# A change to a kernel

A Trainium2 kernel in raw Bass. Each change is traced through the code before it is run; then its result is given, and at the end why.

## The inputs

From the reference program:

~~~python
D_MODEL = 1024
BATCH = 1
SEQ = 1024
DEPTH = 2
Q_BLOCK = 128
NEG_INF = -1e30
MLA_HEADS = 8
MLA_Q_LORA = 256
MLA_KV_LORA = 128
MLA_NOPE_DIM = 64
MLA_ROPE_DIM = 32
MLA_V_DIM = 64
MLA_QK_DIM = MLA_NOPE_DIM + MLA_ROPE_DIM
ROPE_THETA = 10000.0
CONV_CHANNELS = 512
CONV_WIDTH = 31
MIX0_IN = MLA_Q_LORA + MLA_KV_LORA + MLA_ROPE_DIM + 2 * CONV_CHANNELS
MIX0_OUT = MLA_HEADS * MLA_V_DIM + CONV_CHANNELS
NSA_HEADS = 16
NSA_KV_GROUPS = 2
NSA_HEADS_PER_GROUP = NSA_HEADS // NSA_KV_GROUPS
NSA_HEAD_DIM = 64
NSA_KV_WIDTH = NSA_KV_GROUPS * NSA_HEAD_DIM
NSA_IN = NSA_HEADS * NSA_HEAD_DIM + 6 * NSA_KV_WIDTH + 3 * NSA_HEADS
CMP_BLOCK = 32
CMP_STRIDE = 16
CMP_HIDDEN = 128
SLC_BLOCK = 64
SLC_TOP_N = 8
WINDOW = 256
FORCE_SCORE = 1e4
MOE_GROUPS = 4
MOE_EXPERTS_PER_GROUP = 8
MOE_EXPERTS = MOE_GROUPS * MOE_EXPERTS_PER_GROUP
MOE_TOP_K = 2
MOE_HIDDEN = 256
MOE_ROW_BLOCK = 128
kernel_name = "hybrid_mla_conformer_nsa_hmoe"
~~~

The reference program's inputs, by name, type and shape:

~~~text
x: float32 [1, 1024, 1024]
positions: int32 [1, 1024]
norm_mix: float32 [2, 1024]
norm_ffn: float32 [2, 1024]
mix0_w_in: float32 [1, 1024, 1440]
mla_q_a_norm: float32 [1, 256]
mla_w_uq: float32 [1, 256, 768]
mla_kv_a_norm: float32 [1, 128]
mla_w_ukv: float32 [1, 128, 1024]
mla_q_norm: float32 [1, 96]
mla_k_norm: float32 [1, 96]
conv_dw_w: float32 [1, 31, 512]
conv_dw_b: float32 [1, 512]
conv_ln_g: float32 [1, 512]
conv_ln_b: float32 [1, 512]
mix0_w_out: float32 [1, 1024, 1024]
nsa_w_in: float32 [1, 1024, 1840]
nsa_q_norm: float32 [1, 64]
nsa_k_norm_cmp: float32 [1, 64]
nsa_k_norm_slc: float32 [1, 64]
nsa_k_norm_win: float32 [1, 64]
nsa_cmp_pe_k: float32 [1, 32, 64]
nsa_cmp_w1_k: float32 [1, 2048, 128]
nsa_cmp_w2_k: float32 [1, 128, 64]
nsa_cmp_pe_v: float32 [1, 32, 64]
nsa_cmp_w1_v: float32 [1, 2048, 128]
nsa_cmp_w2_v: float32 [1, 128, 64]
nsa_w_out: float32 [1, 1024, 1024]
moe_router_group: float32 [2, 1024, 4]
moe_router_group_b: float32 [2, 4]
moe_router_expert: float32 [2, 1024, 32]
moe_router_expert_b: float32 [2, 32]
moe_w_gate: float32 [2, 32, 1024, 256]
moe_w_up: float32 [2, 32, 1024, 256]
moe_w_down: float32 [2, 32, 256, 1024]
~~~

## The kernel

This version passes the check below. Parts that the changes do not touch are left out, as marked.

~~~python
from contextlib import ExitStack
import numpy as np
import concourse.bass as bass
from concourse import mybir
F32 = mybir.dt.float32
I32 = mybir.dt.int32
U32 = mybir.dt.uint32
ALU = mybir.AluOpType
ACT = mybir.ActivationFunctionType
X_AXIS = mybir.AxisListType.X
P = 128
SEQ = 1024
TILES = SEQ // P
# ... lines 14 to 16 left out
BANK = 512
# ... lines 18 to 27 left out
QK = NOPE + ROPE
# ... lines 29 to 47 left out
    def sem(self, name):
        s = self.stack.enter_context(self.nc.semaphore(f"{self.name}_{name}"))
        Phase.numbers.append(s.num)
        return s
# ... lines 52 to 54 left out
    for first, last in zip([n for n in numbers if n - 1 not in numbers], ends):
# ... lines 56 to 60 left out
        self.eng, self.sem, self.n = eng, sem, 0
    def link(self, ins):
        self.n += 1
        ins.then_inc(self.sem, 1)
        self.eng.wait_ge(self.sem, self.n)
def over(ap, shape):
    return ap.broadcast_to(list(shape))
SMALL_ROWS = TILES + 3 * (CONV // P) + LATENT // P
def load_first(sp, A, x_view, x_rows, x_here, gain, gain_here, taps_rows, small_rows, pos_rows, small_here, w_in, w_here):
# ... lines 70 to 79 left out
    for name in ("conv_dw_b", "conv_ln_g", "conv_ln_b", "mla_q_a_norm", "mla_kv_a_norm"):
        rows = A[name][0].rearrange("(c p) -> c p", p=P)
# ... lines 82 to 85 left out
def first_norm(nc, x_rows, x_here, gain, gain_here, ident, ones, h_cols, scratch, taps_rows, small_rows, pos_rows, small_here,
               taps, small_cols):
    with Phase(nc, "norm0") as ph:
# ... lines 89 to 101 left out
        with nc.Block() as block:
# ... lines 103 to 156 left out
            def _(dve):
# ... lines 158 to 162 left out
                def scale(t):
# ... lines 164 to 191 left out
PAD = TAPS - 1
PE_TAPS = 12
DVE_TAPS = TAPS - PE_TAPS
FIRST_TILES = CONV_TILES - 1
def conv_tap(dve, j, ct, gated, taps, bias, conv, tapped, done):
    to = conv[:, CONV_TILES, :] if j % 2 else conv[:, ct, :]
    shifted, w = gated[ct][:, j:j + SEQ], taps[:, ct, j:j + 1]
# ... lines 199 to 212 left out
def mix0_input(nc, h_cols, w_in, w_in_here, latents, lat_sum, conv, gated, taps, bias, pos, sin, cos, scratch, sig, ident, diag):
    HALVES = SEQ // BANK
    WIDTH = TILES * HALF
    with Phase(nc, "mix0in") as ph:
        freq = ph.sb("freq", [P, HALF])
        ang, turns, shifted = (scratch[:, i * WIDTH:(i + 1) * WIDTH].rearrange("p (t h) -> p t h", t=TILES) for i in range(3))
# ... lines 219 to 330 left out
def project_out(nc, name, layer, o_cols, w_view, x_rows, early_w, early_here, ident, logits, h_dram, x_kept, A, mask_room=None):
# ... lines 332 to 338 left out
    with Phase(nc, name) as ph:
# ... lines 340 to 362 left out
        with nc.Block() as block:
# ... lines 364 to 460 left out
            def _(dve):
# ... lines 462 to 476 left out
                def scale(t):
# ... lines 478 to 514 left out
def mla_inputs(nc, latents, lat_sum, q_cols, k_cols, v_rows, conv, gated, taps, conv_bias, conv_out_cols, ln_g, ln_b,
# ... lines 516 to 525 left out
    with Phase(nc, "mlain") as ph:
# ... lines 527 to 550 left out
        with nc.Block() as block:
# ... lines 552 to 646 left out
            def _(act):
                def scale_latent(t):
                    for p, (lo, hi) in enumerate(((0, Q_LORA), (Q_LORA, Q_LORA + KV_LORA))):
                        act.activation(latents[:, t, lo:hi], latents[:, t, lo:hi], ACT.Copy,
                                       scale=lat_rstd[:, p, t:t + 1]).then_inc(lat_ready, 1)
# ... lines 652 to 726 left out
            def _(dve):
# ... lines 728 to 737 left out
                def rotate(t):
# ... lines 739 to 741 left out
                    rows = qk[:, b]
                    dve.tensor_tensor(rows, rows, over(rstd[:, b, :].unsqueeze(2), (P, HEADS2, QK)), ALU.mult).then_inc(scaled, 1)
# ... lines 744 to 782 left out
                dve.tensor_scalar(lat_sum[:, 0, :], lat_sum[:, 0, :], 1.0 / Q_LORA, RMS_EPS, ALU.mult, ALU.add).then_inc(own, 1)
                dve.tensor_scalar(lat_sum[:, 1, :], lat_sum[:, 1, :], 1.0 / KV_LORA, RMS_EPS, ALU.mult, ALU.add).then_inc(own, 1)
                dve.wait_ge(own, 2)
                dve.reciprocal(lat_sum[:, :, :], lat_sum[:, :, :]).then_inc(own, 1)
# ... lines 787 to 818 left out
def attend(nc, name, steps, ident, loads=None, prepare=None, room=None):
    S = len(steps)
    BR = len(steps[0]["branches"])
    SUB = 2 * BR
    LAST = BR - 1
    AHEAD = 3 if BR == 1 else 4
    BUFS = AHEAD + 1
# ... lines 826 to 838 left out
    with Phase(nc, name) as ph:
# ... lines 840 to 843 left out
        top = ph.sb("top", [P, BUFS, SUB])
# ... lines 845 to 847 left out
        s_ps = [ph.ps(f"scores{h}", (P, 2 * BANK)) for h in range(2)]
        t_ps = [ph.ps(f"turn{i}") for i in range(TURNS)]
        o_ps = ph.ps("values")
        (scored, masked, bias_ready, exp_done, inv_ready, scaled, turned, copied_act, copied_dve, valued, added) = (
            ph.sem(n) for n in ("scored", "masked", "bias", "exp", "inv", "scaled", "turned", "copied_act",
# ... lines 853 to 858 left out
        def copy_group(eng, op, n, sem):
            s, r, lo, hi = flat[n]
            w = 2 * (hi - lo) * P
            eng.wait_ge(turned, n + 1)
            if n >= PT_BUFS:
                eng.wait_ge(valued, n - PT_BUFS + 1)
            op(turned_probs[n % PT_BUFS][:, 0:w], t_ps[n % TURNS][:, 0:w]).then_inc(sem, 1)
        with nc.Block() as block:
# ... lines 867 to 871 left out
            def _(pe):
# ... lines 873 to 877 left out
                def score(s, r):
# ... lines 879 to 888 left out
                    last.then_inc(scored, 1)
                def turn(n):
# ... lines 891 to 898 left out
                    last.then_inc(turned, 1)
                def value(n):
# ... lines 901 to 903 left out
                    if n == first[s] and s:
                        pe.wait_ge(added, s)
# ... lines 906 to 911 left out
                    last.then_inc(valued, 1)
# ... lines 913 to 964 left out
            def _(dve):
                def mask(s, i):
# ... lines 967 to 970 left out
                    dve.wait_ge(scored, BR * s + r + 1)
                    if s >= BUFS and i == 0:
                        dve.wait_ge(turned, first[s - BUFS + 1])
                    dve.tensor_tensor_reduce(part(s, r, h), scores_of(s, r, h), br["mask"], 1.0, -3e38, ALU.add, ALU.max,
                                             top[:, s % BUFS, i:i + 1]).then_inc(masked, 1)
                def biased(s, r):
                    dve.wait_ge(masked, SUB * s + 2 * (r + 1))
                    b, at = s % BUFS, slice(2 * r, 2 * r + 2)
                    if steps[s]["minus"] is None:
                        dve.tensor_scalar(bias[:, b, at], top[:, b, at], -steps[s]["scale"][0], None, ALU.mult).then_inc(bias_ready, 1)
                    else:
                        dve.tensor_tensor(bias[:, b, at], top[:, b, at], steps[s]["minus"], ALU.mult).then_inc(bias_ready, 1)
# ... lines 983 to 986 left out
                def add(s):
                    dve.wait_ge(valued, first[s + 1])
                    to = steps[s]["out"]
                    if steps[s]["add"]:
                        dve.tensor_tensor(to, o_ps[:, 0:P], to, ALU.add).then_inc(added, 1)
                    else:
                        dve.tensor_copy(to, o_ps[:, 0:P]).then_inc(added, 1)
# ... lines 994 to 1027 left out
def mla_attention(nc, q_cols, k_cols, v_rows, causal, o_cols, ident, rows_to_clear, loads):
    with Phase(nc, "mla") as ph:
        cleared = ph.sem("cleared")
        def clear_rows(sp, masked):
            for rows in rows_to_clear:
                for h in range(D // BANK):
                    sp.dma_start(rows[:, h * BANK:(h + 1) * BANK], causal[:, 0:BANK]).then_inc(cleared, 16)
            loads(sp, masked)
            sp.wait_ge(cleared, 16 * len(rows_to_clear) * (D // BANK))
        scale = QK ** -0.5
# ... lines 1038 to 1059 left out
CAP = P // 2
# ... lines 1061 to 1109 left out
def route(nc, name, logits, ident, ones, index, order, order_ready, gates, extra_end, turn_no,
          x_rows, y, loads):
    with Phase(nc, name) as ph:
# ... lines 1113 to 1171 left out
        (made, carry_made, own, exps_ready, exped, weighted, summed, ranked, token_hot_ready, gate_hot_ready, row_hot_ready, indexed) = (ph.sem(n) for n in (
            "made", "carry_made", "own", "exps_ready", "exped", "weighted", "summed", "ranked", "token_hot", "gate_hot", "row_hot", "indexed"))
        MADE = 11 + 2 * GROUPS
        with nc.Block() as block:
# ... lines 1176 to 1180 left out
            def _(pool):
# ... lines 1182 to 1205 left out
                pool.wait_ge(weighted, 1)
# ... lines 1207 to 1232 left out
            def _(act):
                act.wait_ge(exps_ready, 1)
                act.activation(parts[:, :, :], parts[:, :, :], ACT.Exp).then_inc(exped, 1)
                act.wait_ge(exps_ready, 2)
                act.activation(ratio[:, :], ratio[:, :], ACT.Exp).then_inc(exped, 1)
            @block.vector
            def _(dve):
# ... lines 1240 to 1270 left out
                dve.wait_ge(exped, 2)
# ... lines 1272 to 1276 left out
                dve.tensor_tensor(token_gates[:, 1, :], token_gates[:, 0, :], ratio[:, :], ALU.mult).then_inc(weighted, 1)
# ... lines 1278 to 1343 left out
def experts(nc, name, layer, w, w_here, ident, ones, index, order, order_ready, more, gates,
# ... lines 1345 to 1351 left out
    with Phase(nc, name) as ph:
# ... lines 1353 to 1360 left out
        own, more_ready = ph.sem("own"), ph.sem("more")
# ... lines 1362 to 1390 left out
        with nc.Block() as block:
# ... lines 1392 to 1451 left out
            def _(pe):
# ... lines 1453 to 1515 left out
                def down_pair(n):
                    y_taken(n)
                    for half in range(2):
                        for c in range(2):
                            for mine, s in enumerate(buffers(n)):
                                rows = slice(mine * CAP, (mine + 1) * CAP)
# ... lines 1522 to 1552 left out
            def _(act):
# ... lines 1554 to 1560 left out
                def weigh_y(n, b, gate):
                    act.wait_ge(down_done, n + (LEAD + 1))
                    act.activation(y[:, b, 0:BANK], y_ps[0][:, :], ACT.Copy, scale=gate).then_inc(y_act, 1)
# ... lines 1564 to 1656 left out
def take_unit(dve, source, pe_pair, cmp_pair, kind, half, copied):
    for g in range(KV_GROUPS):
        rows = slice(g * HD, (g + 1) * HD)
        for part in range(2):
# ... lines 1661 to 1664 left out
            dve.tensor_tensor(to.rearrange("p (n l) -> p n l", l=CMP_HALF), source[rows, skip:].rearrange("p (n l) -> p n l", l=CMP_HALF),
                              over(pe_pair[rows, kind, part, :].unsqueeze(1), (HD, n, CMP_HALF)), ALU.add).then_inc(copied, 1)
def second_norm(nc, x_rows, used, y_sent, gain_cols, gain_here, ident, h_cols, w_in, w_cmp_here,
                cmp_pair, pe_rows, pe_pair, pe_here, x_view, loads):
    HALF_TILES = TILES // 2
    with Phase(nc, "next") as ph:
# ... lines 1671 to 1678 left out
        whole, squared, own, mean_ready, rstd_ready, rows_ready, turned, copied, unit_done, unit_copied, pe_turned, pe_ready = (
            ph.sem(n) for n in ("whole", "squared", "own", "mean", "rstd", "rows", "turned", "copied", "unit_done", "unit_copied",
# ... lines 1681 to 1686 left out
        with nc.Block() as block:
# ... lines 1688 to 1697 left out
            def _(pe):
                def turn_rows(t):
                    pe.wait_ge(rows_ready, t + 1)
                    if t >= 3:
                        pe.wait_ge(copied, 2 * (t - 2))
# ... lines 1703 to 1705 left out
                    last.then_inc(turned, 1)
                def half_unit(kind, part):
                    if kind == 1 and part == 0:
                        pe.wait_ge(pe_ready, 1)
                    if kind == 0 and part == 0:
                        pe.wait_ge(w_cmp_here, 16)
                        pe.wait_ge(copied, 2 * HALF_TILES)
# ... lines 1713 to 1730 left out
                pe.wait_ge(copied, 2 * TILES)
                spin(pe, ident, turn[0], 22)
            @block.scalar
            def _(act):
# ... lines 1735 to 1739 left out
                def scale(t):
# ... lines 1741 to 1743 left out
                    if t >= 2:
                        act.wait_ge(turned, t - 1)
                    act.activation(h_rows[:, t % 2, :], x_rows[:, t, :], ACT.Copy, scale=rstd[:, t:t + 1]).then_inc(rows_ready, 1)
# ... lines 1747 to 1753 left out
            def _(dve):
                def statistic(t):
                    dve.wait_ge(squared, t + 1)
                    dve.tensor_scalar(mean[:, t:t + 1], total[:, t:t + 1], 1.0 / D, RMS_EPS, ALU.mult, ALU.add).then_inc(own, 1)
                    dve.wait_ge(own, t + 1)
                    dve.reciprocal(mean[:, t:t + 1], mean[:, t:t + 1]).then_inc(mean_ready, 1)
                def copy_tile(t):
                    dve.wait_ge(turned, t + 1)
                    if t == 0:
                        dve.wait_ge(gain_here, 16)
                    for half in range(2):
                        dve.tensor_tensor(columns(t, half), bank(t, half).rearrange("p (c n) -> p c n", c=4),
                                          over(gain_cols[:, 4 * half:4 * half + 4].unsqueeze(2), (P, 4, P)), ALU.mult
                                          ).then_inc(copied, 1)
# ... lines 1768 to 1781 left out
def moe(nc, layer, logits, more, ident, ones, h_dram, x_kept, y, spare_w, shared_w, pool_sems, A, load_next=None):
# ... lines 1783 to 1803 left out
NSA_HEADS = 16
PAIRS = NSA_HEADS // 2
KV_GROUPS = 2
GROUP_HEADS = NSA_HEADS // KV_GROUPS
HD = 64
# ... lines 1809 to 1815 left out
CMP_HALF = CMP_BLOCK // 2
N_CMP = (SEQ - CMP_BLOCK) // CMP_STRIDE + 1
# ... lines 1818 to 1822 left out
SLOPES = [float(np.float32(2.0 ** (-8.0 * (h + 1) / NSA_HEADS))) for h in range(NSA_HEADS)]
# ... lines 1824 to 1830 left out
    def link(self, ins):
        self.n += 1
        ins.then_inc(self.sem, 1)
        self.eng.wait_ge(self.sem, self.i * self.per_turn + self.n)
KC = Q_WIDTH
KS = Q_WIDTH + 2 * KV_WIDTH
def nsa_inputs(nc, h_cols, w_in, w_q_here, w_kv_here, q_cols, k_cols, v_rows, cmp_pair, pe_pair, w1, w2, cmp_gain, cmp_here, k_cmp_pair,
               v_cmp_pair, gates, head_gain, head_gain_here, ident):
    HEADS = NSA_HEADS + 2 * KV_GROUPS
# ... lines 1840 to 1843 left out
    with Phase(nc, "nsain") as ph:
        gain = ph.sb("gain", [P, NSA_HEADS, HD])
        rows = ph.sb("rows", [P, 2, HEADS, HD])
# ... lines 1847 to 1867 left out
        (gain_ready, cmp_done, cmp_copied, projected, copied, squared, reduced, own, rstd_ready, scaled,
         rows_ready, turned, out_act, out_dve) = (ph.sem(n) for n in (
             "gain", "cmp", "cmp_copied", "projected", "copied", "squared", "reduced", "own", "rstd",
             "scaled", "rows_ready", "turned", "out_act", "out_dve"))
        with nc.Block() as block:
            @block.gpsimd
            def _(pool):
                pool.wait_ge(hidden_done, 1)
                pool.memset(k_cmp_pair[:, :, :, :], 0.0).then_inc(zeroed, 1)
                pool.memset(v_cmp_pair[:, :, :, :], 0.0).then_inc(zeroed, 1)
            @block.tensor
            def _(pe):
# ... lines 1880 to 1889 left out
                def queries(t):
                    if t:
                        pe.wait_ge(copied, 4 * (t - 1) + 1)
# ... lines 1893 to 1896 left out
                def keys_and_gates(t):
                    if t:
                        pe.wait_ge(copied, 4 * (t - 1) + 3)
# ... lines 1900 to 1903 left out
                    if t:
                        pe.wait_ge(copied, 4 * t)
                    project(gate_ps[:, 0:NSA_IN - GATES], t, GATES, NSA_IN)
                def columns(t):
                    pe.wait_ge(rows_ready, 3 * t + 1)
                    for g in range(GR):
# ... lines 1910 to 1919 left out
                        last.then_inc(turned, 1)
# ... lines 1921 to 1958 left out
            def _(act):
                def take_squares(t, part):
                    if t:
                        act.wait_ge(reduced, 2 * (t - 1) + part + 1)
                    act.activation(square[:, PARTS[part], :], rows[:, t % 2, PARTS[part], :], ACT.Square).then_inc(squared, 1)
                def take_queries(t):
                    b = t % 2
                    act.wait_ge(projected, 4 * t + 2)
                    if t >= 2:
                        act.wait_ge(turned, GR * (t - 1))
                    act.activation(rows[:, b, 0:NSA_HEADS, :].rearrange("p h d -> p (h d)"), q_ps[:, :], ACT.Copy).then_inc(copied, 1)
                    act.wait_ge(copied, 4 * t + 1)
                    take_squares(t, 0)
                def take_keys_and_gates(t):
# ... lines 1973 to 1975 left out
                    act.activation(rows[:, b, NSA_HEADS:, :].rearrange("p (r h) d -> p r (h d)", r=2), kv[:, :, 0, :],
                                   ACT.Copy).then_inc(copied, 1)
                    act.activation(v_rows[:, t, :, :], kv[:, :, 1, :], ACT.Copy).then_inc(copied, 1)
                    act.wait_ge(copied, 4 * t + 2)
                    take_squares(t, 1)
                    act.wait_ge(projected, 4 * t + 4)
                    act.activation(gates[:, :, :, t].rearrange("p h r -> p r h"),
                                   gate_ps[:, 0:NSA_IN - GATES].rearrange("p (r h) -> p r h", r=BRANCHES),
                                   ACT.Copy).then_inc(copied, 1)
                def root(t, part):
                    act.wait_ge(own, 4 * t + 2 * (part + 1))
# ... lines 1987 to 1989 left out
                def columns(t):
                    for g in (0, 2):
                        act.wait_ge(turned, GR * t + g + 1)
                        act.activation(column_place(t, g), turn[g][:, :].rearrange("p (h n) -> p h n", h=4),
                                       ACT.Copy).then_inc(out_act, 1)
                def compress_sigmoid():
                    act.wait_ge(cubic_ready, 1)
                    act.activation(cube, cube, ACT.Sigmoid, scale=float(2 * np.sqrt(2 / np.pi))).then_inc(sig_ready, 1)
# ... lines 1998 to 2013 left out
            def _(dve):
                mine = Own(dve, own)
                def scale_gain():
                    dve.wait_ge(head_gain_here, 16 * 3)
                    for h in range(NSA_HEADS):
                        dve.tensor_scalar(gain[:, h, :], head_gain[:, 0, :], HD ** -0.5 / SLOPES[h], None, ALU.mult).then_inc(gain_ready, 1)
                def normalise(t, part):
# ... lines 2021 to 2025 left out
                    dve.tensor_reduce(total[:, heads], square[:, heads, :], X_AXIS, ALU.add).then_inc(reduced, 1)
# ... lines 2027 to 2033 left out
                def columns(t):
# ... lines 2035 to 2038 left out
                    dve.tensor_tensor(rows[:, b, 0:NSA_HEADS], rows[:, b, 0:NSA_HEADS], gain[:, :, :], ALU.mult).then_inc(rows_ready, 1)
                    normalise(t, 1)
                    for copy in range(2):
                        dve.tensor_tensor(twice[:, b, :, copy, :].rearrange("p (r g) d -> p r g d", r=2),
                                          rows[:, b, NSA_HEADS:].rearrange("p (r g) d -> p r g d", r=2),
                                          over(head_gain[:, 1:3, :].unsqueeze(2), (P, 2, KV_GROUPS, HD)), ALU.mult).then_inc(rows_ready, 1)
                    dve.wait_ge(turned, GR * t + 2)
# ... lines 2046 to 2066 left out
                def compress_scale(cmp_mine):
# ... lines 2068 to 2070 left out
                    for copy in range(2):
                        dve.tensor_tensor(twice_cmp[:, :, copy * HD:(copy + 1) * HD], k_groups, over(cmp_gain[:, :].unsqueeze(1), shape),
                                          ALU.mult).then_inc(keys_ready, 1)
                def compress_place():
                    dve.wait_ge(cmp_turned, 1)
                    for half in range(2):
                        part = slice(half * HD, (half + 1) * HD)
                        dve.tensor_copy(k_cmp_pair[part, :, half, 0:N_CMP], cmp_turn[part, :].rearrange(by_group, g=KV_GROUPS)[:, :, 0:N_CMP])
# ... lines 2079 to 2096 left out
def load_positions(eng, pe_rows, here, A):
    for k, kind in enumerate(("k", "v")):
        view = A[f"nsa_cmp_pe_{kind}"][0].rearrange("(h l) d -> l h d", h=2)
        for copy in range(2):
            eng.dma_start(pe_rows[:, k, :, copy * HD:(copy + 1) * HD], view).then_inc(here, 16)
COMPRESSION_LOADS = 7
def load_compression(eng, w1, w2, gain, here, A):
    for k, kind in enumerate(("k", "v")):
        w_view = A[f"nsa_cmp_w1_{kind}"][0].rearrange("(l d) n -> d l n", d=HD)
        for half in range(2):
            rows, ls = slice(half * HD, (half + 1) * HD), slice(half * CMP_HALF, (half + 1) * CMP_HALF)
            eng.dma_start(w1[rows, k], w_view[:, ls]).then_inc(here, 16)
# ... lines 2109 to 2114 left out
def small_masks(small):
    near_cmp, seen_cmp, fixed, free = (small[:, lo:lo + n] for lo, n in (
# ... lines 2117 to 2119 left out
    return near_cmp.rearrange(by_tile, t=TILES), seen_cmp, fixed.rearrange(by_tile, t=TILES), free.rearrange(by_tile, t=TILES)
class Masks:
    def __init__(self, ph, room, side, dram, A):
# ... lines 2123 to 2128 left out
        self.near_cmp, self.seen_cmp, self.fixed, self.free = small_masks(side[:, SLOPE_WIDTH:SLOPE_WIDTH + SMALL_WIDTH])
# ... lines 2130 to 2149 left out
    def distances(self, dve, t):
# ... lines 2151 to 2154 left out
        dve.tensor_scalar(self.near_cmp[:, t, :], self.key[:, ends][:, 0:N_CMP], self.query[:, t:t + 1], None,
# ... lines 2156 to 2165 left out
    def hide(self, pool):
        mine = Own(pool, self.pool_own)
# ... lines 2168 to 2170 left out
        for h in range(NSA_HEADS):
            pool.memset(self.slopes[:, h, 0:1], SLOPES[h])
            pool.memset(self.slopes[:, h, 1:2], -SLOPES[h])
# ... lines 2174 to 2178 left out
        mine.link(pool.memset(self.fixed[:, :, 0:1], FORCE_SCORE))
        pool.engine_nop().then_inc(self.fixed_set, 1)
        hide(self.seen_cmp, -(CMP_BLOCK - 1), [[-CMP_STRIDE, N_CMP]], 0.0)
        for t in range(TILES):
            pool.wait_ge(self.dist, 3 * (t + 1))
            at, width = causal_at(t), (t + 1) * P
            hide(self.near[:, at + width - P:at + width], 0, [[-1, P]], -BIG)
            first = max(t + 1 - WIN_BLOCKS, 0) * P
            hide(self.window[:, t, 0:width - first], t * P - first, [[-1, width - first]], -BIG)
            hide(self.window[:, t, 0:width - first], WINDOW - 1 - t * P + first, [[1, width - first]], -BIG, -1)
        hide(self.near_cmp, -(CMP_BLOCK - 1), [[P, TILES], [-CMP_STRIDE, N_CMP]], -BIG)
        pool.engine_nop().then_inc(self.pool_done, 1)
CHOSEN_EARLY = {5: (7, 3), 6: (6, 4)}
def leave_out(dve, g, t, near, chosen, left_out):
    at, n = causal_at(t), (t + 1) * P // SLC_BLOCK
    by_block = "p (j k) -> p j k"
    return dve.tensor_tensor(chosen[g][:, at:at + n * SLC_BLOCK].rearrange(by_block, j=n),
                             near[:, at:at + n * SLC_BLOCK].rearrange(by_block, j=n),
                             over(left_out[:, g, t, 0:n].unsqueeze(2), (P, n, SLC_BLOCK)), ALU.add)
def compressed(nc, q_cols, k_cmp_pair, v_cmp_pair, near_cmp, seen_cmp, fixed, free, slopes, small_here, near_here, gates, near, chosen,
               left_out, o_all, ident):
    W = N_CMP
# ... lines 2201 to 2206 stand in the diff
        p_gated = ph.sb("p_gated", [P, 2, TILES, 2, HD])
        p_cols = ph.sb("p_cols", [P, 2, TILES * P])
        p_sum = ph.sb("p_sum", [P, KV_GROUPS, TILES, PAD])
        top = ph.sb("top", [P, TILES, 2])
        bias = ph.sb("bias", [P, 2, TILES, 2])
        total = ph.sb("total", [P, 2, TILES, 2])
        weight = ph.sb("weight", [P, 2, TILES, 2])
        fours = ph.sb("fours", [P, TILES, PAD // 4])
        score = ph.sb("score", [P, TILES, N_SLC])
        best = ph.sb("best", [P, TILES, 8])
# ... lines 2217 to 2226 stand in the diff
                pool.memset(p_sum[:, :, :, :], 0.0).then_inc(cleared, 1)
                pool.memset(p_gated[:, :, :, :, :], 0.0).then_inc(cleared, 1)
                pool.wait_ge(cleared, 2)
                for i in range(PAIRS):
                    b, total_of = i % 2, p_sum[:, i // PER_GROUP_PAIRS, :, 1:W + 1]
                    pool.wait_ge(weighted, i + 1)
                    if i >= 2:
                        pool.wait_ge(turned, 2 * (i - 1))
                    pool.tensor_tensor(p_gated[:, b, :, :, 0:W], e[:, b, :, :, 0:W], over(weight[:, b].unsqueeze(3), SHAPE),
                                       ALU.mult).then_inc(gated, 1)
                    if i == PAIRS - 1:
                        break
                    pool.wait_ge(p_ready, i + 1)
                    for h in range(2):
                        if i or h:
                            pool.wait_ge(added, 2 * i + h)
# ... lines 2243 to 2254 stand in the diff
                    for half in range(2):
                        if i:
                            pe.wait_ge(copied, 2 * (i - 1) + half + 1)
                        for j in range(4):
                            last = pe.transpose(t_ps[half][:, j * P:(j + 1) * P],
                                                p_gated[:, i % 2, 4 * half + j, :, :].rearrange("p h w -> p (h w)"), ident[:, :])
                        last.then_inc(turned, 1)
                def values(i):
                    for half in range(2):
                        pe.wait_ge(copied, 2 * i + half + 1)
                        if i:
                            pe.wait_ge(out_ready, 2 * (i - 1) + half + 1)
                        pe.matmul(o_ps[half][:, :], v_cmp_pair[:, i // PER_GROUP_PAIRS].rearrange("p h d -> p (h d)"),
                                  p_cols[:, i % 2, half * BANK:(half + 1) * BANK], start=True, stop=True).then_inc(valued, 1)
                score_pair(0)
                score_pair(1)
                for i in range(PAIRS):
                    if i + 2 < PAIRS:
                        score_pair(i + 2)
                    if i:
                        values(i - 1)
                    turn_pair(i)
                values(PAIRS - 1)
# ... lines 2278 to 2331 stand in the diff
                    mine.link(dve.reciprocal(total[:, b], total[:, b]))
                    dve.tensor_tensor(weight[:, b], total[:, b], gates[:, 2 * i:2 * i + 2, 0, :].rearrange("p h t -> p t h"),
                                      ALU.mult).then_inc(weighted, 1)
                    if i >= 2:
                        dve.wait_ge(added, 2 * (i - 1))
                    dve.tensor_tensor(p[:, b, :, :, 0:W], rows, over(total[:, b].unsqueeze(3), SHAPE), ALU.mult).then_inc(p_ready, 1)
                def add_last():
                    i = PAIRS - 1
                    total_of = p_sum[:, i // PER_GROUP_PAIRS, :, 1:W + 1]
                    dve.wait_ge(p_ready, i + 1)
                    for h in range(2):
                        dve.wait_ge(added, 2 * i + h)
                        dve.tensor_tensor(total_of, total_of, p[:, i % 2, :, h, 0:W], ALU.add).then_inc(added, 1)
                def choose(g):
                    rest = left_out[:, g]
                    mine.link(dve.tensor_reduce(fours[:, :, :], p_sum[:, g].rearrange("p t (j n) -> p t j n", n=4), X_AXIS, ALU.add))
                    mine.link(dve.tensor_tensor(score[:, :, :], fours[:, :, 0:N_SLC], p_sum[:, g, :, 4:4 + 4 * (N_SLC - 1) + 1:4], ALU.add))
                    mine.link(dve.tensor_tensor(score[:, :, :], score[:, :, :], free[:, :, :], ALU.mult))
                    mine.link(dve.tensor_tensor(score[:, :, :], score[:, :, :], fixed[:, :, :], ALU.add))
                    for t in range(TILES):
                        dve.max(best[:, t, :], score[:, t, :]).then_inc(own, 1)
                    mine.n += TILES
                    dve.wait_ge(own, mine.n)
                    for t in range(TILES):
                        dve.match_replace(rest[:, t, :], best[:, t, :], score[:, t, :], -BIG).then_inc(own, 1)
                    mine.n += TILES
                    dve.wait_ge(own, mine.n)
# ... lines 2359 to 2370 stand in the diff
                        choose(0)
# ... lines 2372 to 2377 stand in the diff
def nsa_attention(nc, q_cols, k_cols, v_rows, near, chosen, left_out, window, slopes, gates, o_all, ident, loads, room):
    PER_GROUP_PAIRS = PAIRS // KV_GROUPS
    early = [t for ts in CHOSEN_EARLY.values() for t in ts]
    due = {i: (0, t) for i, t in enumerate(TILE_ORDER) if t not in early}
    spread = (PER_GROUP_PAIRS - 1) * TILES // TILES
    due.update({TILES + spread * i: (1, t) for i, t in enumerate(TILE_ORDER)})
    order = sorted(due)
    def choose_blocks(dve, s, prepared):
        if s in due:
            leave_out(dve, *due[s], near, chosen, left_out).then_inc(prepared, 1)
        if s in due and due[s][0] == 0:
            dve.wait_ge(prepared, order.index(s) + 1)
        if s == PER_GROUP_PAIRS * TILES:
            dve.wait_ge(prepared, len(order))
    halves = (slice(0, HD), slice(HD, 2 * HD))
    steps = []
    for pair in range(PAIRS):
        g = pair * KV_GROUPS // PAIRS
        mine = slice(g * HD, (g + 1) * HD)
        for t in TILE_ORDER:
            start = max(t + 1 - WIN_BLOCKS, 0)
            at = causal_at(t)
            steps.append(dict(
                q=[q_cols[rows, pair * SEQ + t * P:pair * SEQ + (t + 1) * P] for rows in halves],
                scale=(SLOPES[2 * pair], SLOPES[2 * pair + 1]), minus=slopes[:, 2 * pair:2 * pair + 2, 1],
                out=o_all[:, pair * SEQ + t * P:pair * SEQ + (t + 1) * P], add=True,
                branches=[
                    dict(blocks=t + 1, mask=chosen[g][:, at:at + (t + 1) * P],
                         gate=[gates[:, 2 * pair + h, 1, t:t + 1] for h in range(2)],
                         k=[lambda lo, hi, rows=rows, g=g: k_cols[rows, g, lo:hi] for rows in halves],
                         v=[lambda b, mine=mine: v_rows[:, b, 0, mine]] * 2),
                    dict(blocks=t + 1 - start, mask=window[:, t, 0:(t + 1 - start) * P],
                         gate=[gates[:, 2 * pair + h, 2, t:t + 1] for h in range(2)],
                         k=[lambda lo, hi, rows=rows, start=start, g=g: k_cols[rows, KV_GROUPS + g, start * P + lo:start * P + hi]
                            for rows in halves],
# ... lines 2413 to 2421 left out
def layer1(nc, A, arena, w_in_here, x_rows, used, y_sent, gates, logits, ident, h_dram, x_before, x_kept, mask_dram):
    q_cols = x_rows
    x_view = x_before[0:SEQ, :].rearrange("(t p) d -> p t d", p=P)
    w_out_view = A["nsa_w_out"][0].rearrange("(c p) n -> p c n", p=P)
    with Phase(nc, "layer1") as ph:
        k_cols = ph.sb("k_cols", [P, 2 * KV_GROUPS, SEQ])
        v_rows = ph.sb("v_rows", [P, TILES, 2, KV_WIDTH])
        o_all = ph.sb("o_all", [P, PAIRS * SEQ])
        pair_width = KV_GROUPS * 2 * HD
        k_cmp_pair, v_cmp_pair = (o_all[:, lo:lo + pair_width].rearrange("p (g h d) -> p g h d", g=KV_GROUPS, h=2)
                                  for lo in (PAIRS * SEQ - 2 * pair_width, PAIRS * SEQ - pair_width))
        cmp_width = 2 * KV_GROUPS * SEQ
        cmp_pair = o_all[:, 0:cmp_width].rearrange("p (k g n) -> p k g n", k=2, g=KV_GROUPS)
        w1 = o_all[:, cmp_width:].rearrange("p (k l n) -> p k l n", k=2, l=CMP_HALF)
        cmp_here, x_back, w_out_here, small_here, near_here, window_here = (
            ph.sem(n) for n in ("cmp_here", "x_back", "w_out_here", "small_here", "near_here", "window_here"))
        with Phase(nc, "l1b") as first:
# ... lines 2439 to 2443 left out
            w2 = first.sb("w2", [P, 2, HD])
            pe_pair = first.sb("pe_pair", [P, 2, 2, CMP_HALF])
            cmp_gain = first.sb("cmp_gain", [N_CMP, HD])
            head_gain = first.sb("head_gain", [P, 3, HD])
# ... lines 2448 to 2459 left out
            nsa_inputs(nc, h_cols, w_in, w_q_here, w_kv_here, q_cols, k_cols, v_rows, cmp_pair, pe_pair, w1, w2, cmp_gain, cmp_here,
                       k_cmp_pair, v_cmp_pair, gates, head_gain, head_gain_here, ident)
        with Phase(nc, "l1c") as mid:
# ... lines 2463 to 2468 left out
            q_flat = q_cols[:, :, :].rearrange("p c n -> p (c n)")
            with Phase(nc, "l1d") as inner:
                small = inner.sb("small", [P, SMALL_WIDTH])
                near_cmp, seen_cmp, fixed, free = small_masks(small)
                at = CAUSAL_WIDTH + WINDOW_WIDTH
                nc.sync.dma_start(small[:, :], mask_dram[:, at + SLOPE_WIDTH:]).then_inc(small_here, 16)
                nc.sync.dma_start(arena[:, len(SHARED_BUFS) * SHARED_SIZE + 4 * BANK:len(SHARED_BUFS) * SHARED_SIZE + 4 * BANK + SLOPE_WIDTH], mask_dram[:, at:at + SLOPE_WIDTH]).then_inc(small_here, 16)
                nc.sync.dma_start(near[:, :], mask_dram[:, 0:CAUSAL_WIDTH]).then_inc(near_here, 16)
                nc.sync.dma_start(window[:, :, :].rearrange("p t n -> p (t n)"), mask_dram[:, CAUSAL_WIDTH:at]).then_inc(window_here, 16)
                compressed(nc, q_flat, k_cmp_pair, v_cmp_pair, near_cmp, seen_cmp, fixed, free, slopes, small_here, near_here, gates, near,
                           (chosen, near), left_out, o_all, ident)
            w_out = chosen[:, 0:CHUNKS * BANK].rearrange("p (c n) -> p c n", c=CHUNKS)
            def loads(sp, masked):
                per_pair = 2 * 2 * TILES
                for pair in range(PAIRS):
                    sp.wait_ge(masked, per_pair * (pair + 1))
                    if pair == PAIRS // KV_GROUPS - 1:
# ... lines 2486 to 2489 left out
            nsa_attention(nc, q_flat, k_cols, v_rows, near, (chosen, near), left_out, window, slopes, gates, o_all, ident, loads,
                          arena[:, len(SHARED_BUFS) * SHARED_SIZE:len(SHARED_BUFS) * SHARED_SIZE + 4 * BANK])
            nc.vector.wait_ge(x_back, 16 * TILES)
            project_out(nc, "out1", 1, o_all[:, :].rearrange("p (c n) -> p c n", c=CHUNKS), w_out_view, x_rows, w_out, w_out_here,
                        ident, logits, h_dram, x_kept, A)
def layer0(nc, A, x_rows, logits, ident, ones, rows_to_clear, h_dram, x_kept, mask_dram):
    q_cols = x_rows
    x_view = A["x"].rearrange("b (t p) d -> p (b t) d", p=P)
    with Phase(nc, "layer0") as ph:
# ... lines 2499 to 2507 left out
        with Phase(nc, "l0a") as inner:
            conv = inner.sb("conv", [P, CONV_TILES + 1, SEQ])
            gated_last = inner.sb("gated_last", [P, PAD + SEQ])
            gated = [v_flat[:, ct * (PAD + SEQ):(ct + 1) * (PAD + SEQ)] for ct in range(FIRST_TILES)] + [gated_last]
# ... lines 2512 to 2525 left out
            small_here, mla_here = inner.sem("small_here"), inner.sem("mla_here")
# ... lines 2527 to 2565 left out
        ident = ph.sb("ident", [P, P])
# ... lines 2567 to 2603 left out
~~~

## The check

Each version is built for the chip and then run in the instruction-level simulator with its race detector on. The run must end, and the outputs must be finite and agree with the reference within bounds. A version can fail by a data race, a semaphore race, a deadlock, NaN or inf, wrong values, a read of memory that it has not written, or a refusal by the build. The simulator fills memory that was never written with NaN and refuses most reads of bytes that still belong to an earlier tile.

## Change 1, to the kernel above

~~~diff
--- before.py
+++ after.py
@@ -2201,6 +2201,7 @@
     PAD = 68
     SHAPE = (P, TILES, 2, W)
     PER_GROUP_PAIRS = PAIRS // KV_GROUPS
+    EXPS = 2 * TILES
     with Phase(nc, "cmpatt") as ph:
         e = ph.sb("e", [P, 2, TILES, 2, HD])
         p = ph.sb("p", [P, 2, TILES, 2, HD])
@@ -2217,10 +2218,10 @@
         s_ps = [ph.ps(f"s_ps{i}", (P, 2 * BANK)) for i in range(2)]
         t_ps = [ph.ps(f"t_ps{i}") for i in range(2)]
         o_ps = [ph.ps(f"o_ps{i}") for i in range(2)]
-        (cleared, scored, taken, own, shifted, exped, weighted, p_ready, gated, added, turned, copied, valued, out_ready) = (
-            ph.sem(n) for n in ("cleared", "scored", "taken", "own", "shifted", "exped", "weighted", "p_ready", "gated",
+        (cleared, scored, own, peaked, exped, weighted, p_ready, gated, added, turned, copied, valued, out_ready) = (
+            ph.sem(n) for n in ("cleared", "scored", "own", "peaked", "exped", "weighted", "p_ready", "gated",
                                 "added", "turned", "copied", "valued", "out_ready"))
-        gates_ready = ph.sem("gates_ready")
+        gates_ready, last_ready = ph.sem("gates_ready"), ph.sem("last_ready")
         with nc.Block() as block:
             @block.gpsimd
             def _(pool):
@@ -2243,12 +2244,20 @@
                         pool.tensor_tensor(total_of, total_of, p[:, b, :, h, 0:W], ALU.add).then_inc(added, 1)
             @block.tensor
             def _(pe):
+                def add_in_place(i, half, rows, start):
+                    grid = s_ps[i % 2][:, half * BANK:(half + 1) * BANK].rearrange("p (t h w) -> p t h w", t=TILES // 2, h=2)
+                    return pe.matmul(grid[:, :, :, 0:W], ident[:, :], over(rows, (P, TILES // 2, 2, W)), start=start, stop=not start)
                 def score_pair(i):
+                    if i == 0:
+                        pe.wait_ge(small_here, 32)
                     if i >= 2:
-                        pe.wait_ge(taken, i - 1)
-                    for t in range(TILES):
-                        last = pe.matmul(s_ps[i % 2][:, t * P:(t + 1) * P], q_cols[:, i * SEQ + t * P:i * SEQ + (t + 1) * P],
-                                         k_cmp_pair[:, i // PER_GROUP_PAIRS].rearrange("p h c -> p (h c)"), start=True, stop=True)
+                        pe.wait_ge(exped, EXPS * (i - 1))
+                    for half in range(2):
+                        add_in_place(i, half, near_cmp[:, 4 * half:4 * half + 4, :].unsqueeze(2), True)
+                        for t in range(4 * half, 4 * half + 4):
+                            last = pe.matmul(s_ps[i % 2][:, t * P:(t + 1) * P].rearrange("p (h w) -> p h w", h=2)[:, :, 0:W],
+                                             q_cols[:, i * SEQ + t * P:i * SEQ + (t + 1) * P],
+                                             k_cmp_pair[:, i // PER_GROUP_PAIRS, :, 0:W], start=False, stop=t % 4 == 3)
                     last.then_inc(scored, 1)
                 def turn_pair(i):
                     pe.wait_ge(gated, i + 1)
@@ -2278,54 +2287,52 @@
             @block.scalar
             def _(act):
                 def exps(i):
-                    act.wait_ge(shifted, i + 1)
+                    act.wait_ge(peaked, i + 1)
                     if i >= 2:
+                        act.wait_ge(gated, i - 1)
                         act.wait_ge(p_ready, i - 1)
                     for t in range(TILES):
                         for h in range(2):
-                            act.activation(e[:, i % 2, t, h, 0:W], e[:, i % 2, t, h, 0:W], ACT.Exp, scale=SLOPES[2 * i + h],
+                            act.activation(e[:, i % 2, t, h, 0:W], s_ps[i % 2][:, (2 * t + h) * HD:(2 * t + h) * HD + W], ACT.Exp, scale=SLOPES[2 * i + h],
                                            bias=bias[:, i % 2, t, h:h + 1], accum_out=total[:, i % 2, t, h:h + 1]).then_inc(exped, 1)
-                def outputs(i):
-                    for half in range(2):
-                        act.wait_ge(valued, 2 * i + half + 1)
-                        act.activation(o_all[:, i * SEQ + half * BANK:i * SEQ + (half + 1) * BANK], o_ps[half][:, :],
-                                       ACT.Copy).then_inc(out_ready, 1)
                 flat = gates[:, :, :, :].rearrange("p h r t -> p (h r t)")
                 act.activation(flat, flat, ACT.Sigmoid).then_inc(gates_ready, 1)
                 exps(0)
                 for i in range(PAIRS):
                     if i + 1 < PAIRS:
                         exps(i + 1)
-                    if i:
-                        outputs(i - 1)
                     for half in range(2):
                         act.wait_ge(turned, 2 * i + half + 1)
                         if i >= 2:
                             act.wait_ge(valued, 2 * (i - 2) + half + 1)
                         act.activation(p_cols[:, i % 2, half * BANK:(half + 1) * BANK], t_ps[half][:, :], ACT.Copy).then_inc(copied, 1)
-                outputs(PAIRS - 1)
+                for half in range(2):
+                    i = PAIRS - 1
+                    act.wait_ge(valued, 2 * i + half + 1)
+                    act.activation(o_all[:, i * SEQ + half * BANK:i * SEQ + (half + 1) * BANK], o_ps[half][:, :],
+                                   ACT.Copy).then_inc(last_ready, 1)
             @block.vector
             def _(dve):
                 mine = Own(dve, own)
-                def shift(i):
+                def peak(i):
                     b = i % 2
-                    rows = e[:, b, :, :, 0:W]
                     dve.wait_ge(scored, i + 1)
+                    if i:
+                        dve.wait_ge(peaked, i)
+                    mine.link(dve.tensor_reduce(top[:, :, :], s_ps[b][:, :].rearrange("p (t h w) -> p t h w", t=TILES, h=2)[:, :, :, 0:W],
+                                                X_AXIS, ALU.max))
                     if i >= 2:
-                        dve.wait_ge(gated, i - 1)
-                        dve.wait_ge(p_ready, i - 1)
-                    dve.tensor_tensor(rows, s_ps[b][:, :].rearrange("p (t h w) -> p t h w", t=TILES, h=2)[:, :, :, 0:W],
-                                      over(near_cmp[:, :, :].unsqueeze(2), SHAPE), ALU.add).then_inc(taken, 1)
-                    dve.wait_ge(taken, i + 1)
-                    mine.link(dve.tensor_reduce(top[:, :, :], rows, X_AXIS, ALU.max))
-                    if i >= 2:
-                        dve.wait_ge(exped, 2 * TILES * (i - 1))
+                        dve.wait_ge(exped, EXPS * (i - 1))
                     dve.tensor_tensor(bias[:, b], top[:, :, :], over(slopes[:, 2 * i:2 * i + 2, 1].unsqueeze(1), (P, TILES, 2)),
-                                      ALU.mult).then_inc(shifted, 1)
+                                      ALU.mult).then_inc(peaked, 1)
+                def outputs(i):
+                    for half in range(2):
+                        dve.wait_ge(valued, 2 * i + half + 1)
+                        dve.tensor_copy(o_all[:, i * SEQ + half * BANK:i * SEQ + (half + 1) * BANK], o_ps[half][:, :]).then_inc(out_ready, 1)
                 def normalise(i):
                     b = i % 2
                     rows = e[:, b, :, :, 0:W]
-                    dve.wait_ge(exped, 2 * TILES * (i + 1))
+                    dve.wait_ge(exped, EXPS * (i + 1))
                     mine.link(dve.tensor_tensor(e[:, b, 0, :, 0:W], e[:, b, 0, :, 0:W], over(seen_cmp[:, :].unsqueeze(1), (P, 2, W)), ALU.mult))
                     mine.link(dve.tensor_reduce(total[:, b, 0, :], e[:, b, 0, :, 0:W], X_AXIS, ALU.add))
                     mine.link(dve.tensor_scalar(total[:, b], total[:, b], 1e-20, None, ALU.max))
@@ -2359,12 +2366,14 @@
                     mine.link(dve.tensor_tensor(rest[:, :, :], rest[:, :, :], score[:, :, :], ALU.is_equal))
                     mine.link(dve.tensor_scalar(rest[:, :, :], rest[:, :, :], -BIG, None, ALU.mult))
                 dve.wait_ge(small_here, 32)
-                shift(0)
+                peak(0)
                 for i in range(PAIRS):
                     if i + 1 < PAIRS:
-                        shift(i + 1)
+                        peak(i + 1)
                     if i == 0:
                         dve.wait_ge(gates_ready, 1)
+                    if i >= 2:
+                        outputs(i - 2)
                     normalise(i)
                     if i == PER_GROUP_PAIRS:
                         dve.wait_ge(added, 2 * PER_GROUP_PAIRS)
@@ -2372,6 +2381,7 @@
                         dve.wait_ge(near_here, 16)
                     for t in CHOSEN_EARLY.get(i, ()):
                         mine.link(leave_out(dve, 0, t, near, chosen, left_out))
+                outputs(PAIRS - 2)
                 add_last()
                 dve.wait_ge(added, 2 * PAIRS)
                 choose(1)
~~~

### Trace

1. The diff in order.
 - `EXPS = 2 * TILES` = 16.
 - Semaphores: `taken` and `shifted` go; `peaked` and `last_ready` come.
 - PE: `add_in_place` puts `near_cmp` into `s_ps` through `ident`. `score_pair` gains a wait on `small_here`, waits on `exped` instead of `taken`, and writes only 63 of each 64 columns, accumulating.
 - ACT: `exps` reads `s_ps` and writes `e`; `outputs` leaves, except pair 7 under `last_ready`.
 - DVE: `shift` becomes `peak`, which reduces straight from `s_ps`; `outputs(0..6)` arrive.

2. Names. The tuple has 13 names and the string list has 13 in the same order. With the two extra semaphores that makes 15, against 14 + 1 before. No printed line still uses `taken` or `shifted`. PSUM: `s_ps` takes 2 x 2 banks, `t_ps` 2 and `o_ps` 2, which is 8 as before.

3. Is the mask matmul legal? `N_CMP` = (1024 - 32)/16 + 1 = 63. The output for one half is [128, 4, 2, 63], 504 columns inside one 512-column bank. The moving operand is `near_cmp[:, 4h:4h+4, :].unsqueeze(2)`, [128, 4, 1, 63] spread to [128, 4, 2, 63]: partition plus three free dims, with a zero step on h. The stationary operand is `ident`, 128 x 128, in SBUF. Both have 128 contraction partitions starting at 0, and the result is the mask on its own partitions.

4. Do the accumulate flags keep the mask? The Trainium skill's PSUM page says that a starting matmul clears the bits of the whole bank over the quadrants written, and that a later one adds where the bit is set. For half 0, the mask matmul has `start=True` and sets the bits at columns 64k..64k+62, k = 0..7. Tiles 0..3 then write t*128 + h*64 + 0..62 with `start=False`: every target has its bit set, so each adds once. Half 1 starts in the next bank, so its clear does not touch half 0. `stop` comes at t = 3 and 7; the page gives that flag no hardware effect. MATMULs finish in program order, so the increment on tile 7 covers both banks.

5. Is the never-written column 63 of each block read? `peak` takes `[:, :, :, 0:W]` and `exps` takes `(2*t+h)*HD` to `+W`. At t=7, h=1 that is 960..1022. Neither reaches column 63. The layout agrees with the old t*128 + h*64, and `k_cmp_pair[:, g, :, 0:W]` drops only the padding column.

6. Who writes `near_cmp` before PE reads it? It is part of `small`, loaded by a DMA that adds 16; the slopes DMA adds 16 more. `pe.wait_ge(small_here, 32)` is the full total of both, so one DMA's partial increments cannot satisfy it. Later pairs follow on the same queue. No printed line of the phase writes `near_cmp`.

7. Could 0 times a masked entry give NaN? The mask uses `-BIG`, whose value is left out. A finite value contributes zero from the other rows, leaving mask + score as before. The subtraction of the maximum uses the same stored sums, so a fully masked row behaves as it did when `e` held them.

8. Reuse of `s_ps`. Pair 2 writes `s_ps[0]` after `exped` >= 16, all of `exps(0)`. `exps(0)` waited on `peaked` >= 1, and the bias op behind that count came after the linked reduce of `s_ps[0]`. So both readers are finished. Pair 7 waits for 96 = `exps(5)`. The bank rule also forbids two readers at once: DVE reads `s_ps[b]` before `peaked`, ACT after it, and `peak(i+1)` is in the other two banks.

9. Reuse of `top`, `bias`, `e` and `total`.
 - `top`: `peak(1)` waits `peaked` >= 1, so the bias op that read it has completed. The linked reduce orders the read after the write.
 - `bias[b]`: `peak(2)` waits `exped` >= 16, the last reads by `exps(0)`.
 - `e[0]`: `exps(2)` waits `gated` >= 1, where Pool has read it, and `p_ready` >= 1, where DVE has read it. The `gated` wait removed from `shift` has moved here.
 - `total[0]`: its readers are the `weight` product and the `p` product. `gated` >= 1 needs `weighted` >= 1, and `p_ready` covers the second. At i=7 the waits are 6 and 6, that is pair 5.

10. `o_ps` hand-over. `values(i)` waits `out_ready` 2(i-1)+half+1, now raised only by DVE. For i=1: 1 and 2, from `outputs(0)`. For i=7: 13 and 14, from `outputs(6)`. `outputs(i)` waits `valued` 2i+half+1. ACT touches `o_ps` only for pair 7, after `valued` 15 and 16; those matmuls already followed DVE's last reads of the same banks. No two engines meet in a bank.

11. Does the last output destroy live data? `o_all` has 8192 columns; `k_cmp_pair` lies at 7680..7935 and `v_cmp_pair` at 7936..8191. Pair 7 half 1 writes 7680..8191, over both. ACT waits `valued` >= 16 first, which is the last matmul that reads `v_cmp_pair`; the key reads finished long before through `scored`, `peaked` and `exped`. Half 0 writes 7168..7679, clear of them. `outputs(0..6)` stay below 7168.

12. Deadlock at the start. PE scores pairs 0 and 1. DVE runs `peak(0)`, `peak(1)`, `normalise(0)`; ACT runs `exps(0)`, `exps(1)`, then copies(0). PE's `score_pair(2)` needs 16, available, and then `turn_pair(0)` needs `gated` 1, given after `normalise(0)`. ACT's copies(0) follow. DVE at i=1: `peak(2)` needs `scored` 3 and `exped` 16. Both arrive.

13. Middle trip, DVE i=2: `peak(3)` needs `scored` 4 and `exped` 32. `score_pair(3)` is in PE trip 1, after `turn_pair(0)`, and needs only 32. Then `outputs(0)` needs `valued` 1 and 2: `values(0)` comes next on PE and needs `copied` 1 and 2, which ACT does after `exps(1)`. Neither needs `normalise(2)`. Then `normalise(2)` needs 48; ACT's `exps(2)` needs `peaked` 3, `gated` 1 and `p_ready` 1, all earlier. No circle.

14. Last trip, DVE i=7: `outputs(5)` needs `valued` 12, from `values(5)` in PE trip 6, whose `out_ready` 9 and 10 came from `outputs(4)` in DVE trip 6. After the loop, `outputs(6)` needs 13 and 14, from `values(6)` in PE trip 7, before `turn_pair(7)`; it waits for 11 and 12, already given. `values(7)` then gets 13 and 14. ACT, finished with copies(7), waits for 15 and 16. Everything ends. Each changed count has one incrementing engine, and multiples of 16 on `exped` mean whole pairs.

15. Engine legality of the moved reads. ACT and DVE may read fp32 PSUM, and DVE has one PSUM input in `tensor_reduce` and in `tensor_copy`. The outputs are SBUF. Nothing new is given to Pool.

16. Weighing. No fault was found in flags, columns, handshakes or order. The riskiest new access is the accumulation of scores onto the PE-written mask in one bank; it is closed by the single `start=True` per half with `start=False` on tiles inside the same strided columns. The overwrite of `v_cmp_pair` by the last output is closed by `act.wait_ge(valued, 2 * i + half + 1)`. Remaining doubt lies in how the builder treats the broadcast moving operand and in the unseen value of `BIG`. The forecast is a pass.

Verdict before the run: it passes the check (chance of passing: 86 in 100).

### Result

The version passed the check. It also gave the right result on a Trainium2 chip.

## Why change 1 passed

A near version failed with a semaphore race:

~~~text
SemaphoreRace: Activation (I-9511) increments semaphore 187:cmpatt_out_ready from 14 to 15 and is not ordered after PE (I-9314)'s wait for it >= 14, which can be met by DVE (I-9724) (incremented it to 14) and also by this update: on hardware the wait may pass after either.
~~~

From that version to this one:

~~~diff
--- before.py
+++ after.py
@@ -2222,5 +2222,5 @@
             ph.sem(n) for n in ("cleared", "scored", "own", "peaked", "exped", "weighted", "p_ready", "gated",
                                 "added", "turned", "copied", "valued", "out_ready"))
-        gates_ready = ph.sem("gates_ready")
+        gates_ready, last_ready = ph.sem("gates_ready"), ph.sem("last_ready")
         with nc.Block() as block:
             @block.gpsimd
@@ -2311,5 +2311,5 @@
                     act.wait_ge(valued, 2 * i + half + 1)
                     act.activation(o_all[:, i * SEQ + half * BANK:i * SEQ + (half + 1) * BANK], o_ps[half][:, :],
-                                   ACT.Copy).then_inc(out_ready, 1)
+                                   ACT.Copy).then_inc(last_ready, 1)
             @block.vector
             def _(dve):
~~~

The easiest place to break is the hand-over of `o_ps` at pair 7. `values(7)` waits `pe.wait_ge(out_ready, 2 * (i - 1) + half + 1)`: 13 for half 0, 14 for half 1. The thirteenth and fourteenth increments must be DVE's copies in `outputs(6)`, because the half-1 matmul then overwrites `o_ps[1]`, which the fourteenth copy reads.

In the near version ACT's pair-7 copies also raised `out_ready`. ACT's half-0 copy waits only for `valued` >= 15. That comes from the half-0 matmul, which needs `out_ready` >= 13 and not 14. So ACT's increment could arrive before DVE's fourteenth and meet PE's wait for 14. The message names this set: ACT from 14 to 15, PE's wait for 14, DVE's increment to 14.

Here ACT raises `last_ready`, on which no printed line waits, and `out_ready` counts DVE's in-order copies alone: 14 increments for pairs 0 to 6. The deciding rule comes from the message: a wait must not be reachable by an increment that is ordered neither after it nor after the increments that it counts. Before the change ACT made all the copies, so its own order, pair 6 before pair 7, protected the same count. The near version has a simulator result only; its chip behaviour is not run.

The trace in hindsight. The forecast was right. Steps 10 and 14 decided it: `out_ready` is "now raised only by DVE", and "Each changed count has one incrementing engine". Recounted: waits 13 and 14 at i=7, supplied by `outputs(6)`, and `last_ready` for `valued` 15 and 16. Step 10 does not spell out that ACT's half 0 could overtake DVE's half 1 if the semaphore were shared, though its count excludes it. Step 7 leaned on `BIG`, whose value is left out, and step 16 left open the broadcast moving operand. The pass and the correct chip result settle both for this kernel's inputs.

To carry over. When the copies that free a buffer move to another engine but the last one stays behind, check whether that last increment can arrive before the moved engine's final one and meet a wait meant for it; if so, it needs its own semaphore or a wait that orders it after that final one.
